# A change to a kernel

A Trainium2 kernel in raw Bass. Each change is traced through the code before it is run; then its result is given, and at the end why.

## The inputs

From the reference program:

~~~python
D_MODEL = 1024
BATCH = 1
SEQ = 1024
DEPTH = 1
DEC_BATCH = 8
DEC_SEQ = 4
PAST_LEN = 1024
PAGE_SIZE = 128
D_MIX = D_MODEL
M_HEADS = 4
M_HEAD_DIM = D_MIX // 2 // M_HEADS
D_M = M_HEADS * M_HEAD_DIM
M_CHUNK = 64
CONV_W = 4
N_HEADS = 8
N_HEAD_DIM = (D_MIX - D_M) // N_HEADS
D_N = N_HEADS * N_HEAD_DIM
KV_HEADS = 2
GQA = N_HEADS // KV_HEADS
D_CMP = 16
L_CMP = 2 * D_CMP
L_SEL = 64
TOP_N = 16
WINDOW = 512
Q_BLOCK = 128
SEL_RATIO = L_SEL // D_CMP
SLC_W = tuple([1.0] + [2.0] * (SEL_RATIO - 1) + [1.0])
ROT_DIM = N_HEAD_DIM // 4
ROPE_THETA = 500000.0
NORM_EPS = 1e-6
NEG = -1e30
FORCE = 1e4
KV_W = 2 * KV_HEADS * N_HEAD_DIM
SPLITS = (D_M, D_M, D_M, D_M, D_M, M_HEADS, M_HEADS, D_N, KV_W, KV_W, KV_W, 3 * N_HEADS, D_N)
D_IN = sum(SPLITS)
kernel_name = 'hymba_mlstm_nsa_decode_step'
_drawn_inputs = setup_inputs
def setup_inputs(seed: int = 0) -> dict:
    key = jax.random.key(seed)
    ks = jax.random.split(key, 24)
    f32 = jnp.float32
    n_pages = PAST_LEN // PAGE_SIZE
    n_used = DEC_BATCH * n_pages
    n_pool = n_used + max(n_used // 4, 1)
    win_buf = min(WINDOW, PAST_LEN)
    kvw = (2, KV_HEADS, N_HEAD_DIM)
    def nrm(k, shape, s=1.0):
        return s * jax.random.normal(k, shape, f32)
    page_table = jax.random.permutation(ks[9], n_pool)[:n_used].reshape(DEC_BATCH, n_pages).astype(jnp.int32)
    return {
        'x_prompt': nrm(ks[0], (BATCH, SEQ, D_MODEL)),
        'x_sample': nrm(ks[1], (DEC_BATCH, DEC_SEQ, D_MODEL)),
        'cache_kv_cmp': nrm(ks[2], (DEPTH, n_pool, PAGE_SIZE) + kvw),
        'cache_kv_sel': nrm(ks[3], (DEPTH, n_pool, PAGE_SIZE) + kvw),
        'cache_kv_win': nrm(ks[4], (DEPTH, DEC_BATCH, win_buf) + kvw),
        'state_conv': nrm(ks[5], (DEPTH, DEC_BATCH, CONV_W - 1, 2 * D_M)),
        'state_C': nrm(ks[6], (DEPTH, DEC_BATCH, M_HEADS, M_HEAD_DIM, M_HEAD_DIM), 0.05),
        'state_n': nrm(ks[7], (DEPTH, DEC_BATCH, M_HEADS, M_HEAD_DIM), 0.2),
        'state_m': nrm(ks[8], (DEPTH, DEC_BATCH, M_HEADS)),
        'page_table': page_table,
        'g_pre': 1.0 + nrm(ks[10], (DEPTH, D_MODEL), 0.05),
        'w_in': nrm(ks[11], (DEPTH, D_MODEL, D_IN), D_MODEL ** -0.5),
        'b_igate': nrm(ks[12], (DEPTH, M_HEADS), 0.1),
        'b_fgate': jnp.linspace(3.0, 6.0, M_HEADS, dtype=f32)[None, :] + nrm(ks[13], (DEPTH, M_HEADS), 0.1),
        'w_conv': nrm(ks[14], (DEPTH, CONV_W, 2 * D_M), CONV_W ** -0.5),
        'b_conv': nrm(ks[15], (DEPTH, 2 * D_M), 0.02),
        'w_cmp': nrm(ks[16], (DEPTH, 2, L_CMP, N_HEAD_DIM, N_HEAD_DIM), (L_CMP * N_HEAD_DIM) ** -0.5),
        'pe_cmp': nrm(ks[17], (DEPTH, 2, L_CMP, N_HEAD_DIM), 0.5),
        'w_out': nrm(ks[18], (DEPTH, D_MIX, D_MODEL), D_MIX ** -0.5),
        'g_post': 1.0 + nrm(ks[19], (DEPTH, D_MODEL), 0.05),
    }
def setup_inputs(seed=0):
    import zlib
    import numpy as np
    out = dict(_drawn_inputs(seed))
    spreads = {}
    factors = {}
    for name, (base, spread) in spreads.items():
        noise = np.random.default_rng([zlib.crc32(name.encode()), seed]).standard_normal(out[name].shape)
        drawn = base * np.exp(spread * noise) if base else spread * noise
        out[name] = jnp.asarray(drawn.astype(out[name].dtype))
    for name, factor in factors.items():
        out[name] = (out[name] * factor).astype(out[name].dtype)
    return out
~~~

## The kernel

This version passes the check below. Parts that the changes do not touch are left out, as marked.

~~~python
import math
from contextlib import ExitStack
import numpy as np
import concourse.bass as bass
from concourse import mybir
F32 = mybir.dt.float32
BF16 = mybir.dt.bfloat16
I32 = mybir.dt.int32
ALU = mybir.AluOpType
ACT = mybir.ActivationFunctionType
AX = mybir.AxisListType
P = 128
D = 1024
KC = D // P
T = 1024
NT = T // P
SB, ST = 8, 4
# ... lines 18 to 21 left out
NH, ND, KVH = 8, 64, 2
GQ = NH // KVH
# ... lines 24 to 26 left out
DCMP, LCMP = 16, 32
# ... lines 28 to 56 left out
K_ID = 0
# ... lines 58 to 139 left out
def build(nc, I, O):
    ctx = ExitStack()
    with ctx:
        ctx.enter_context(nc.allow_non_contiguous_dma(reason="small parameter rows"))
# ... lines 144 to 146 left out
        ident = cst[:, K_ID:K_ID + P]
# ... lines 148 to 155 left out
        WR = sb("WR", [P, 2 * KC * 512])
# ... lines 157 to 159 left out
        VV = sb("VV", [P, NT * MH * (MD + 1)])
# ... lines 161 to 164 left out
        MT = sb("MT", [P, 5136])
        PS = ctx.enter_context(nc.psum_tensor("PS", [P, 8 * 512], F32))
        def bank(b, n=1):
            return PS[:, b * 512:(b + n) * 512]
# ... lines 169 to 250 left out
        cm = VV[:, 0:4096].rearrange("p (s a x) -> p s a x", s=2, a=4)
        cx = MT[:, 0:2048].rearrange("p (c h s n) -> p c h s n", c=2, h=KVH, s=8)
# ... lines 253 to 324 left out
        slot = lambda b: b % 4 if b < 7 else 0
        cms = [x.rearrange("p (a x) -> p a x", a=4) for x in (WR[:, 0:2048], WR[:, 2048:4096], WR[:, 4096:6144], pairs3)]
# ... lines 327 to 392 left out
        cm_in = sem("cm_in")
        cm_sorted = sem("cm_sorted")
        cx_turned = sem("cx_turned")
        cx_ready = sem("cx_ready")
        cmp_done = sem("cmp_done")
# ... lines 398 to 456 left out
        cm_s_in = [sem(f"cm_s_in{n}") for n in range(4)]
# ... lines 458 to 478 left out
        pair_bank = lambda q, ch: (4 if q else 1) + ch % 2
# ... lines 480 to 487 left out
        OUT_ORDER = [(0, h, c) for h in range(2) for c in range(6)] + [(0, h, c) for h in range(2) for c in (6, 7)] \
# ... lines 489 to 526 left out
        def _(sp):
# ... lines 528 to 535 left out
            def load_w(g):
# ... lines 537 to 539 left out
                if name in ("q_n", "z_n"):
                    dst = wr[:, g % 2, :].rearrange("p (k g h d) -> p k g h d", k=KC, g=GQ, h=KVH)
                    src = w[:, :, c0:c0 + width].rearrange("p k (h g d) -> p k h g d", h=KVH, g=GQ)
                    for k in range(KC):
                        for h in range(KVH):
                            sp.dma_start(dst[:, k, :, h, :], src[:, k, h, :, :]).then_inc(w_in_s[g % 2], 16)
# ... lines 546 to 550 left out
            sp.dma_start(ident, I["consts"][:, K_ID:K_ID + P]).then_inc(x_in[0], 16)
# ... lines 552 to 574 left out
            sp.dma_start(O["s_kv_win"][0, :, 0:WIN - ST, :, :, :].rearrange("b t x h d -> b (t x h d)"),
                         I["cache_kv_win"][0, :, ST:WIN, :, :, :].rearrange("b t x h d -> b (t x h d)")).then_inc(win_copied, 16)
            def store_mlstm():
                sp.wait_ge(gates_in, 3)
                sp.dma_start(O["p_m"].rearrange("l b h -> h (l b)"), mlast[0:MH, :]).then_inc(outs_done, 16)
                sp.wait_ge(pc_ready, 1)
                for j in range(8):
                    sp.dma_start(O["p_conv"].rearrange("l b w c -> (l b w) c")[:, j * P:(j + 1) * P],
                                 pconv_t[3 * j:3 * j + 3, :]).then_inc(outs_done, 16)
                sp.wait_ge(fin_ready, 1)
                sp.dma_start(O["p_C"].rearrange("l b h v k -> v (l b h) k"), rm.rearrange("p (h k) -> p h k", h=MH)).then_inc(state_stored, 16)
                sp.dma_start(O["p_n"].rearrange("l b h k -> (l b h) k"), ctn[0:MH, :]).then_inc(outs_done, 16)
            store_sample(0)
            for g in range(NG):
                if g == 8:
                    store_mlstm()
                    sp.wait_ge(m3_done, NT)
                    sp.wait_ge(state_stored, 16)
                    sp.dma_start(pe_rows, I["pe_cmp"].rearrange("l c (s r) d -> (l c s) (r d)", r=2)).then_inc(pe_in, 16)
# ... lines 594 to 601 stand in the diff
                        sp.dma_start(O["p_kv_cmp"].rearrange("l b t a h d -> (l b t) (a h d)")[i * P:(i + 1) * P, :],
                                     stage_kv[:, i % 2, :]).then_inc(stored_kv[i % 2], 16)
                if g in (6, 7):
                    for i in range(NT):
                        sp.wait_ge(kv_rot, (g - 6) * NT + i + 1)
                        if g == 6:
                            dst = O["p_kv_sel"].rearrange("l b t a h d -> (l b t) (a h d)")[i * P:(i + 1) * P, :]
                            sp.dma_start(dst, kvn[:, i, 0:KV]).then_inc(stored_rot, 16)
                        elif i >= NT - WB:
                            r = i - (NT - WB)
                            dst = O["p_kv_win"].rearrange("l b t a h d -> (l b t) (a h d)")[r * P:(r + 1) * P, :]
                            sp.dma_start(dst, kvn[:, i, KV:2 * KV]).then_inc(stored_rot, 16)
                if g + 1 in SLOTS:
                    store_sample(g + 1)
                if g + 2 < NG:
                    load_w(g + 2)
                if g == 5:
                    for c in range(2):
                        for f in range(2):
                            src = I["w_cmp"][0, c, f * DCMP:(f + 1) * DCMP, :, :].rearrange("(s r) d e -> (r d) s e", r=2)
                            sp.dma_start(wc[:, c, :, f, :], src).then_inc(wc_in, 16)
            def page(b, n):
                return sp.value_load(table[0:1, b * NPG + n:b * NPG + n + 1], min_val=0, max_val=I["cache_kv_cmp"].shape[1] - 1)
            def load_cmp(b):
                if b >= 4:
# ... lines 627 to 633 stand in the diff
                        src = I["cache_kv_sel"][0, bass.ds(held[j][n], 1), :, :, :, :]
                        sp.dma_start(pages[j][:, n, :], src.rearrange("o p x h d -> (o p) (x h d)")).then_inc(page_in, 16)
            def load_half(x, landed):
                for j in range(4):
                    for n in range(NPG):
                        src = I["cache_kv_sel"][0, bass.ds(held[4 + j][n], 1), :, x, :, :].rearrange("o p h d -> (o p) (h d)")
                        sp.dma_start(pages[j][:, n, x * P:(x + 1) * P], src).then_inc(landed, 16)
            def load_windows(g, js):
                for j in js:
                    src = I["cache_kv_win"][0, 4 * g + j, :, :, :, :].rearrange("(n p) x h d -> p n (x h d)", p=P)
                    sp.dma_start(wpages[:, j, :, :], src).then_inc(wpage_in, 16)
            def load_wo(c):
                for h in range(KVH):
                    r = DM + (h * GQ + c - 4) * ND
                    sp.dma_start(wo[h * ND:(h + 1) * ND, c, :], I["w_out"][0, r:r + ND, :]).then_inc(wo_late, 16)
            def store_state(h):
                sp.wait_ge(cn_ready, h + 1)
                sp.dma_start(O["s_C"][:, :, h, :, :].rearrange("l b v k -> v (l b) k"), c_all[h]).then_inc(c_in[h], 16)
# ... lines 652 to 673 left out
                sp.dma_start(c_all[h], I["state_C"][:, :, h, :, :].rearrange("l b v k -> v (l b) k")).then_inc(c_in[h], 16)
            load_cmp(6)
            load_pages((3, 1))
            load_cmp(7)
            sp.wait_ge(s_rot, 3)
            for name, k, c0 in (("s_kv_cmp", 7, 0), ("s_kv_sel", 7, KV)):
                sp.dma_start(O[name].rearrange("l b t x h d -> (l b t) (x h d)"), us[:, k, c0:c0 + KV]).then_inc(s_outs, 16)
            for b in range(SB):
                sp.dma_start(O["s_kv_win"][0, b, WIN - ST:WIN, :, :, :].rearrange("t x h d -> t (x h d)"),
                             us[b * ST:(b + 1) * ST, 8, 0:KV]).then_inc(s_outs, 16)
            sp.wait_ge(qk_rows_ready, 1)
            for b in range(SB):
                sp.dma_start(O["s_conv"][0, b, :, :], MT[b * ST + 1:(b + 1) * ST, 512:1536]).then_inc(s_outs, 16)
            sp.wait_ge(f_dve, 5)
            sp.dma_start(O["s_m"].rearrange("l b h -> h (l b)"), m0[0:MH, :]).then_inc(s_outs, 16)
            sp.dma_start(O["s_n"].rearrange("l b h k -> (l b) (h k)"), n_new[0:SB, :]).then_inc(s_outs, 16)
            store_state(0)
            store_state(1)
            sp.wait_ge(cx_turned, 4 * SB)
            load_windows(0, (0, 1))
            store_state(2)
            for h in range(2):
                sp.wait_ge(c_in[h], 2 * 16)
            load_pages((0,))
            store_state(3)
            sp.wait_ge(s_outs, 20 * 16)
            sp.dma_start(gpost, I["g_post"].partition_broadcast(P)).then_inc(gp_in, 16)
            for h in range(2, MH):
                sp.wait_ge(c_in[h], 2 * 16)
            load_pages((2,))
            sp.wait_ge(cx_turned, 4 * (SB + 1))
            load_windows(0, (2, 3))
            sp.wait_ge(cmp_done, 2 * SB + 1)
            load_wo(6)
            sp.wait_ge(cmp_done, 2 * (SB + 1))
            load_wo(7)
            sp.wait_ge(num_done, MH)
            for i in range(2):
                sp.dma_start(xr[:, i, :], xf[i * P:(i + 1) * P, :]).then_inc(xr_in[i], 16)
            for j in range(4):
                r, c = slice(j * NS, (j + 1) * NS), slice(j * 256, (j + 1) * 256)
                sp.dma_start(gpost_s[r, :], I["g_post"][:, c].partition_broadcast(NS)).then_inc(gp_in, 16)
                sp.dma_start(xr_s[r, :], xs[:, c]).then_inc(gp_in, 16)
            held = {b: [page(b, n) for n in range(NPG)] for b in range(4, SB)}
            sp.wait_ge(kb_turned, 8)
            load_half(0, page_in)
            sp.wait_ge(g_pe, GPE(0, "pv0"))
            load_half(1, v_in)
            sp.wait_ge(g_pe, GPE(0, "pv1"))
            load_windows(1, range(4))
            sp.wait_ge(ys_dve, 1)
            for j in range(4):
                sp.dma_start(O["y_sample"].rearrange("b t d -> (b t) d")[:, j * 256:(j + 1) * 256], yr_s[j * NS:(j + 1) * NS, :])\
# ... lines 727 to 737 left out
        def _(pool):
# ... lines 739 to 757 left out
            nc.gpsimd.memset(vct_bd, 0.0).then_inc(blocks_zeroed, 1)
            def rotate(x, trig, heads, tmp, rows=P):
                c = trig[0:rows, 0:HALF].unsqueeze(1).unsqueeze(1).broadcast_to([rows, heads, 2, HALF])
                s = trig[0:rows, HALF:2 * HALF].unsqueeze(1).unsqueeze(1).broadcast_to([rows, heads, 2, HALF])
                a = tmp[0:rows, 0:16 * heads].rearrange("p (h a d) -> p h a d", h=heads, a=2)
                b = tmp[0:rows, 16 * heads:32 * heads].rearrange("p (h a d) -> p h a d", h=heads, a=2)
                link(nc.gpsimd.tensor_tensor(a, x, c, ALU.mult))
                link(nc.gpsimd.tensor_tensor(b, x, s, ALU.mult))
                link(nc.gpsimd.tensor_tensor(x[:, :, 0, :], a[:, :, 0, :], b[:, :, 1, :], ALU.subtract))
                return nc.gpsimd.tensor_tensor(x[:, :, 1, :], a[:, :, 1, :], b[:, :, 0, :], ALU.add)
            trig = cst[:, K_ROPE:K_END].rearrange("p (i c) -> p i c", c=2 * HALF)
            for g in (6, 7):
                for i in range(NT):
                    pool.wait_ge(evac_act, evacuated(first_tile(g) + i, "act"))
                    if g + i > 6:
                        pool.wait_ge(kv_rot, (g - 6) * NT + i)
# ... lines 774 to 782 stand in the diff
                ins.then_inc(cm_sorted, 1)
            sort_pairs(0, cm[:, 0, :, :], cm[:, 1, :, :])
            for i in range(NT):
                pool.wait_ge(q_turned, i + 1)
                if i:
                    pool.wait_ge(proj_done, ALL)
                    pool.wait_ge(q_rot, i)
                x = qn[:, i, :].rearrange("p (h x) -> p h x", h=NH)[:, :, 0:2 * HALF].rearrange("p h (a d) -> p h a d", a=2)
                rotate(x, trig[:, i, :], NH, rq if i else rq0).then_inc(q_rot, 1)
                if i == 0:
                    pool.wait_ge(kt_turned, 4)
                    pool.wait_ge(stored_rot, (NT + WB) * 16)
                    link(nc.gpsimd.memset(mask_blocks[:, 0:13, :], 0.0))
                    for n, c in ((7, K_CAUSAL), (8, K_OLD), (12, K_CAUSAL)):
                        ins = nc.gpsimd.tensor_copy(mask_blocks[:, n, :], masks[:, c:c + P])
                    ins.then_inc(blocks_zeroed, 1)
                pool.wait_ge(sum8_ready, i + 1)
                pool.wait_ge(pc_exp, i + 1)
                p8 = pc.rearrange("p (h n) -> p h n", h=NH)
                s8 = sum8 if i else sum0
                nc.gpsimd.tensor_tensor(p8, p8, s8.unsqueeze(2).broadcast_to([P, NH, NCMP]), ALU.mult).then_inc(pc_scaled, 1)
# ... lines 804 to 810 stand in the diff
                ins.then_inc(cm_sorted, 1)
            pool.wait_ge(qr_turned, NT)
            sort_sample(0)
            sort_sample(1)
            pool.wait_ge(on_ready, NT)
            nc.gpsimd.memset(XT[:, 3968:3968 + SB * P], 0.0).then_inc(blocks_zeroed, 1)
            sort_sample(2)
            nc.gpsimd.memset(gr, 0.0)
            nc.gpsimd.memset(ga_s, 0.0)
            nc.gpsimd.memset(qbd_raw, 0.0)
            nc.gpsimd.memset(qblk, 0.0)
            nc.gpsimd.memset(qbd_rot, 0.0).then_inc(f_zero, 1)
            sort_sample(3)
            pool.wait_ge(us_in, 2 * 16)
            strig = trig[:, NT, :]
            pool.wait_ge(f_pe, 1)
# ... lines 827 to 837 left out
        def _(act):
# ... lines 839 to 851 left out
            for i in range(NT + 1):
                rows = P if i < NT else NS
                act.wait_ge(x_in[i], 16 if i else 2 * 16)
                link(nc.scalar.activation(xsq[0:rows, :], xa[i][0:rows, :], ACT.Square,
                                          accum_out=ssum[0:rows, i:i + 1]))
                nc.scalar.activation(rstd[0:rows, i:i + 1], ssum[0:rows, i:i + 1], ACT.Sqrt,
                                     scale=1.0 / D, bias=eps_col[0:rows, :]).then_inc(ss_ready, 1)
            def evac_sample(n, k):
# ... lines 860 to 864 left out
                nc.scalar.activation(stage_s[0:r, m % 2, :], bank(4 + n % 4)[0:r, 0:P], ACT.Copy)\
                    .then_inc(evac_act, 1)
            act.wait_ge(zeros_ready, ZEROS)
            def take_third(u, third):
# ... lines 869 to 872 left out
                ins = nc.scalar.activation(raw[:, u % 2, 3 + t:3 + t + w], b[:, 0:w], ACT.Copy)
                if third == 2:
                    ins = nc.scalar.activation(sqk[:, u, :], b[:, w:THIRD], ACT.Copy)
# ... lines 876 to 882 left out
            for j in range(4):
                nc.scalar.activation(by_tile(raw_rows, j), by_bank(bank(0, 2)[32 * j:32 * j + 2 * MH, :]), ACT.Copy)
# ... lines 885 to 888 left out
            for n, c in enumerate((MROW_I, MROW_F)):
                nc.scalar.activation(stage_s[0:NS, 0, c:c + MH], bank(2)[0:NS, n * MH:(n + 1) * MH], ACT.Copy)
            nc.scalar.activation(stage_s[0:NS, 0, MROW_G:MROW_G + 3 * NH], bank(2)[0:NS, 2 * MH:32], ACT.Copy).then_inc(gate_rows, 1)
# ... lines 892 to 914 left out
            def conv_tanh(u):
                act.wait_ge(conv_done, u + 1)
                dst = (qt if u < 4 else kt)[:, u % 4, :]
                nc.scalar.activation(dst, acc[:, u % 2, :], ACT.Tanh).then_inc(tanh_done, 1)
# ... lines 919 to 945 left out
            for n in range(first_tile(5), first_tile(8)):
# ... lines 947 to 950 left out
                else:
                    act.wait_ge(proj_done, n + 1)
                    if g == 5:
                        nc.scalar.activation(qn[:, i, :], b, ACT.Copy, scale=ND ** -0.5).then_inc(evac_act, 1)
                    elif g == 6:
                        if i >= 2:
                            act.wait_ge(stored_kv[i % 2], i // 2 * 16)
                        nc.scalar.activation(stage_kv[:, i % 2, :], b[:, 0:KV], ACT.Copy)
                        nc.scalar.activation(kvn[:, i, 0:KV], b[:, KV:2 * KV], ACT.Copy).then_inc(evac_act, 1)
                    else:
                        nc.scalar.activation(kvn[:, i, KV:2 * KV], b[:, 0:KV], ACT.Copy).then_inc(evac_act, 1)
                if mstep(n):
                    stage, c = mstep(n)
                    if stage == 0:
                        act.wait_ge(rm_ready, c + 1)
                        for h in range(MH):
                            ins = nc.scalar.activation(dmat[:, h * P:(h + 1) * P], rm[:, h * P:(h + 1) * P], ACT.Exp,
                                                       bias=gcol[:, c, 0, h:h + 1])
                        ins.then_inc(d_ready, 1)
                    elif stage == 1:
                        if c + 1 < NT:
                            load_rows(c + 1)
                    elif stage == 2:
                        act.wait_ge(m3_done, c + 1)
                        nc.scalar.activation(qt[:, :, c * P:(c + 1) * P],
# ... lines 976 to 987 stand in the diff
                if part == 0:
                    act.wait_ge(q_turned, i + 1)
                    nc.scalar.activation(qraw_of(i), bank(aux_bank(i, part)), ACT.Copy).then_inc(qraw_ready, 1)
                elif part == 1:
                    act.wait_ge(sc_read, i + 1)
                    nc.scalar.activation(pc, sc, ACT.Exp).then_inc(pc_exp, 1)
                elif part == 2:
                    act.wait_ge(qr_turned, i + 1)
                    ins = nc.scalar.activation(qz_of(i), bank(aux_bank(i, part)).rearrange("p (g t) -> p g t", g=GQ), ACT.Copy)
                    ins.then_inc(qz_ready, 1)
                else:
                    act.wait_ge(pct_turned, i + 1)
                    if i:
                        act.wait_ge(oc_done, i)
                    nc.scalar.activation(ptc, bank(7), ACT.Copy).then_inc(ptc_ready, 1)
            act.wait_ge(h_ready, NT)
            for r in range(TILES[8]):
# ... lines 1005 to 1012 left out
                if r == 3:
                    act.wait_ge(state_stored, 16)
                    take_pairs(0, (0, 1), cx)
                if r == 4:
                    take_pairs(0, (2, 3), cx)
# ... lines 1018 to 1031 left out
            def take_turned(p, h):
# ... lines 1033 to 1036 left out
                for j in range(0, nb, 4):
                    n, y = min(4, nb - j), turn_count[2 * p + h] + j // 4
                    act.wait_ge(p_turned, y + 1)
                    nc.scalar.activation(pt[q % 2][:, h, j:j + n, g % 2 * P:(g % 2 + 1) * P],
                                         bank(4 + y % 2)[:, 0:n * P].rearrange("p (k t) -> p k t", k=n), ACT.Copy)\
# ... lines 1042 to 1065 left out
            nc.scalar.activation(krep, qks[:, 4:8, :].unsqueeze(2).broadcast_to([P, MH, 2, NS]), ACT.Copy)
            nc.scalar.activation(gsig[0:NS, :], us[:, 0, MROW_G:MROW_G + 24], ACT.Tanh, scale=0.5).then_inc(f_act, 1)
            act.wait_ge(qk_rows_turned, 1)
            nc.scalar.activation(us[:, 1, :], bank(2)[0:NS, :], ACT.Copy)
            nc.scalar.activation(us[:, 2, :], bank(3)[0:NS, :], ACT.Copy).then_inc(qk_rows_ready, 1)
            take_sample(3, (0, 1))
            act.wait_ge(f_dve, 1)
            rows = row8.rearrange("p (a x) -> p a x", a=8)[0:MH, :, :]
            link(nc.scalar.activation(rows[:, 2, :], rows[:, 2, :], ACT.Exp))
            nc.scalar.activation(rows[:, 3, :], rows[:, 2, :], ACT.Ln, bias=1.0).then_inc(f_act, 1)
# ... lines 1076 to 1079 left out
            nc.scalar.activation(gr[32:32 + MH, 0:NS], rows[:, 2, :], ACT.Exp)
            nc.scalar.activation(gr[64:64 + MH, 0:NS], rows[:, 5, :], ACT.Exp, scale=-1.0)
            nc.scalar.activation(ga_s[32:32 + MH, :].rearrange("p (r t) -> p r t", r=2),
                                 rows[:, 7, :].unsqueeze(1).broadcast_to([MH, 2, NS]), ACT.Exp, bias=lns_col[0:MH, :])
# ... lines 1084 to 1086 left out
            def spread_q(dst, src):
                for h in range(KVH):
                    r = slice(h * ND, (h + 1) * ND)
                    d = dst[r, :].rearrange("p (b h t g) -> p h g b t", b=SB, h=KVH, t=ST)[:, h, :, :, :]
                    s_ = src[r, :].rearrange("p (g b t) -> p g b t", g=GQ, b=SB)
                    for g in range(GQ):
                        nc.scalar.activation(d[:, g, :, :], s_[:, g, :, :], ACT.Copy, scale=ND ** -0.5)
# ... lines 1094 to 1096 left out
            nc.scalar.activation(kn_t, bank(3)[:, 384:384 + 2 * NS], ACT.Copy).then_inc(f_act, 1)
# ... lines 1098 to 1110 left out
            def take_numerators(h):
                act.wait_ge(num_done, h + 1)
                nc.scalar.activation(num_s, bank(7)[:, 0:P], ACT.Copy).then_inc(f_act, 1)
            for h in range(MH):
                for half in range(2):
                    act.wait_ge(c_turned, 2 * h + half + 1)
                    if h >= 2 and half == 0:
                        act.wait_ge(num_done, h - 1)
                    nc.scalar.activation(cts[h % 2][:, 4 * half:4 * half + 4, :],
                                         bank(2 + half).rearrange("p (b k) -> p b k", b=4), ACT.Copy).then_inc(ct_ready, 1)
# ... lines 1121 to 1132 left out
            def square(n):
                i, half = divmod(n, 2)
                if half == 0 and i:
# ... lines 1136 to 1140 left out
                nc.scalar.activation(ysq, bank(2 + 3 * half), ACT.Square, accum_out=yss[:, i % 2 * 2 + half:i % 2 * 2 + half + 1])\
                    .then_inc(y_sq, 1)
                if half and i:
# ... lines 1144 to 1147 left out
            def store(i):
                for n, c in enumerate([slice(0, D)] if i + 1 < NT else [slice(0, 512), slice(512, D)]):
                    act.wait_ge(y_ready, i + 1 + n)
                    act.dma_start(O["y_prompt"][0, i * P:(i + 1) * P, c], yr[:, i % 2, c]).then_inc(y_stored[i % 2], 16)
# ... lines 1152 to 1157 left out
            for g in range(2):
                for src, what, c, step in ((scs[:, 0:P], "cmp_max", c_cmp, "cmp"), (ps_[0], "max0", c_br[0], "new"),
# ... lines 1160 to 1162 left out
                    nc.scalar.activation(src, src, ACT.Exp, bias=c[:, 0:1], accum_out=c[:, 1:2]).then_inc(g_act, 1)
# ... lines 1164 to 1173 left out
        def _(dve):
# ... lines 1175 to 1183 left out
            def turn_in(i):
                dve.wait_ge(x_turned, i + 2)
                for half in range(2 if i < NT else 1):
                    rows = 64 if i < NT else NS
                    b = bank(i % 2 * 2 + half)[:, 0:KC * rows].rearrange("p (k t) -> p k t", k=KC)
                    g = par[:, 0:KC].unsqueeze(2).broadcast_to([P, KC, rows])
                    t = i * P + half * 64
                    ins = nc.vector.tensor_tensor(xt[:, :, t:t + rows], b, g, ALU.mult)
                ins.then_inc(xt_ready, 1)
            def scale_in(i):
                rows = P if i < NT else NS
                dve.wait_ge(ss_ready, i + 1)
                link(nc.vector.reciprocal(rstd[0:rows, i:i + 1], rstd[0:rows, i:i + 1]))
                nc.vector.tensor_scalar(xa[i][0:rows, :], xa[i][0:rows, :], rstd[0:rows, i:i + 1], None,
# ... lines 1198 to 1256 left out
            def gate_columns():
                for half in range(2):
                    dve.wait_ge(gcols_turned, half + 1)
                    src = bank(half).rearrange("p (c a x) -> p c a x", c=4, a=4)[:, :, 0:3, 0:MH]
                    nc.vector.tensor_copy(gcol[:, 4 * half:4 * half + 4, :, :], src).then_inc(gcols_ready, 1)
# ... lines 1262 to 1288 left out
            for c in range(NT):
                ts = slice(c * P, (c + 1) * P)
# ... lines 1291 to 1356 left out
            def sum_blocks(q, c, out):
                tmp, b = ctmp_k if q else ctmp, bank(cmp_bank(q, c))
                dve.wait_ge(cb_ready, 1)
                dve.wait_ge(cmp_done, 2 * q + c + 1)
                if c and q:
                    dve.wait_ge(vc_turned, q)
                for h in range(KVH):
                    r, n = slice(h * ND, (h + 1) * ND), h * NCMP
# ... lines 1365 to 1446 left out
            def take_outputs(i):
                dve.wait_ge(pv_done, 4 * (i + 1))
                tt = slice(i * P, (i + 1) * P)
# ... lines 1450 to 1481 left out
            rows = row8.rearrange("p (a x) -> p a x", a=8)[0:MH, :, :]
            b4 = lambda x: x.rearrange("p (b t) -> p b t", b=SB)
            link(ts_(rows[:, 0, :], bank(7)[MROW_I:MROW_I + MH, 0:NS], bias_i[0:MH, :], None, op0=ALU.add))
            link(nc.vector.tensor_copy(rows[:, 1, :], bank(7)[MROW_F:MROW_F + MH, 0:NS]))
            link(ts_(rows[:, 1, :], rows[:, 1, :], bias_f[0:MH, :], None, op0=ALU.add))
            stt(rows[:, 2, :], rows[:, 1, :], -1.0, rows[:, 1, :], op0=ALU.mult, op1=ALU.min).then_inc(f_dve, 1)
# ... lines 1488 to 1496 left out
            fl_s, b_s, m_s, a_s, r_s = rows[:, 3, :], rows[:, 4, :], rows[:, 5, :], rows[:, 6, :], rows[:, 7, :]
            link(stt(fl_s, rows[:, 1, :], 0.0, fl_s, op0=ALU.min, op1=ALU.subtract))
# ... lines 1499 to 1502 left out
            for t in range(ST):
                link(tt(b4(m_s)[:, :, t], b4(fl_s)[:, :, t], b4(m_s)[:, :, t - 1] if t else m0[0:MH, :], ALU.add))
                link(tt(b4(m_s)[:, :, t], b4(m_s)[:, :, t], b4(rows[:, 0, :])[:, :, t], ALU.max))
            link(tt(a_s, rows[:, 0, :], b_s, ALU.subtract))
# ... lines 1507 to 1510 left out
            link(tt(b4(rows[:, 2, :]), b4(r_s), bc4(m0[0:MH, :]), ALU.add))
# ... lines 1512 to 1590 left out
            def scale_rows(n):
                i, half = divmod(n, 2)
                if n == 0:
                    dve.wait_ge(gp_in, 9 * 16)
                if half == 0 and i >= 2:
                    dve.wait_ge(y_stored[i % 2], i // 2 * 16)
                dve.wait_ge(y_sq, n + 1)
                if half:
                    s1 = yss[:, i % 2 * 2:i % 2 * 2 + 2]
                    tt(s1[:, 0:1], s1[:, 0:1], s1[:, 1:2], ALU.add).then_inc(y_sum, 1)
                c = slice(half * 512, half * 512 + 512)
                tt(yr[:, i % 2, c], bank(2 + 3 * half), gpost[:, c], ALU.mult).then_inc(y_tmp, 1)
                if half == 0 and i:
                    finish_rows(i - 1)
            def finish_rows(i):
# ... lines 1606 to 1610 left out
                for c in [slice(0, D)] if i + 1 < NT else [slice(0, 512), slice(512, D)]:
# ... lines 1612 to 1617 left out
            for g in range(2):
# ... lines 1619 to 1704 left out
                for h in range(KVH):
                    r = slice(h * ND, (h + 1) * ND)
                    src = bank(7)[0:ND, 0:P].rearrange("p (j h t g) -> p h g j t", j=4, h=KVH, t=ST)[:, h, :, :, :]
                    n = slice(g * 16, g * 16 + 16)
                    ins = tt(an_s[r, :, n].rearrange("p g (j t) -> p g j t", j=4), src,
# ... lines 1710 to 1719 left out
        def _(pe):
            mm = nc.tensor.matmul
            def turn_x(i):
                rows = 64 if i < NT else NS
# ... lines 1724 to 1726 left out
                for k in range(KC):
                    for half in range(2 if i < NT else 1):
                        r = slice(64 * half, 64 * half + rows)
                        ins = nc.tensor.transpose(bank(i % 2 * 2 + half)[:, k * rows:(k + 1) * rows],
                                                  xa[i][r, k * P:(k + 1) * P], ident[r, r])
# ... lines 1732 to 1739 left out
            nc.tensor.transpose(bank(4)[:, 0:48], par_rows[0:48, :], ident[0:48, 0:48]).then_inc(x_turned, 1)
# ... lines 1741 to 1763 left out
            def gate_columns():
                pe.wait_ge(gates_exp, 2)
                pe.wait_ge(gates_in, 4)
                for c in range(NT):
                    ins = nc.tensor.transpose(bank(c // 4)[:, c % 4 * P:(c % 4 + 1) * P], g4[:, c * P:(c + 1) * P], ident)
                    if c % 4 == 3:
                        ins.then_inc(gcols_turned, 1)
                for h in range(MH):
                    mm(bank(2)[:, h * NT:(h + 1) * NT], ident[:, h:h + 1].to_broadcast([P, P]), dec_rows, start=True, stop=True)
                for i in range(NT):
                    ins = nc.tensor.transpose(bank(2)[:, 64 + 32 * i:96 + 32 * i], gt_rows[:, i * P:(i + 1) * P], ident[32:64, 32:64])
                ins.then_inc(gcols_turned, 1)
            def step(stage, c):
                ts = slice(c * P, (c + 1) * P)
                hs = lambda h: slice(h * P, (h + 1) * P)
                if stage == 0:
# ... lines 1780 to 1785 left out
                    for h in range(MH):
                        nc.tensor.transpose(bank(2)[:, hs(h)], kt[:, h, ts], ident)
# ... lines 1788 to 1790 left out
                elif stage == 1:
# ... lines 1792 to 1798 left out
                    for h in range(MH):
                        dst = bank(2 + h // 2)[:, h % 2 * 129:h % 2 * 129 + 129]
                        ins = mm(dst, wt[:, hs(h)], vv[:, c, h, :], start=True, stop=c == 0)
                        if c:
                            ins = mm(dst, qi[:, hs(h)], ct[:, c % 2, h, :], start=False, stop=True)
                    ins.then_inc(m2_done, 1)
                else:
                    pe.wait_ge(h_ready, c + 1)
                    for h in range(MH):
                        ins = nc.tensor.transpose(bank(0)[:, hs(h)], an[:, hs(h)], ident)
                    ins.then_inc(m3_done, 1)
            def turn_keys(m):
                n = KT_ORDER[m]
                if m == 0:
                    pe.wait_ge(kv_rot, 2 * NT)
                    pe.wait_ge(pc_ready, 1)
                    pe.wait_ge(h_ready, NT)
                    pe.wait_ge(cx_ready, 3)
                if m == 1:
                    pe.wait_ge(cx_ready, 4)
                if m == 3:
                    pe.wait_ge(kt_ready, 2)
                for k in range(4):
# ... lines 1822 to 1835 stand in the diff
                    pe.wait_ge(f_dve, 6)
                elif q:
                    pe.wait_ge(cmp_ready, 2 * q)
                for c in cs:
                    pe.wait_ge(cx_ready, 4 * q + 2 * c + 2)
                    if c and 0 < q < SB:
                        pe.wait_ge(vc_ready, q)
                    for s in range(8):
                        ins = mm(bank(cmp_bank(q, c))[:, 0:2 * NCMP], wc[:, c, s, :, :].rearrange("p f e -> p (f e)"), cx[:, c, :, s, :],
                                 start=s == 0, stop=s == 7)
                    ins.then_inc(cmp_done, 1)
            def turn_values(q):
                pe.wait_ge(cmp_ready, 2 * q + 2)
                if q:
                    pe.wait_ge(vc_ready, q)
                nc.tensor.transpose(bank(1)[:, P:2 * P], vct_bd, ident).then_inc(vc_turned, 1)
            idb = masks[:, K_ID:K_ID + P]
            def aux(i, part):
                if part == 0:
                    if i:
                        pe.wait_ge(ptc_ready, i)
                    for g in range(GQ):
                        ins = nc.tensor.transpose(bank(aux_bank(i, part))[:, g * P:(g + 1) * P], qn[:, i, g * P:(g + 1) * P], ident)
# ... lines 1859 to 1868 left out
                elif part == 2:
# ... lines 1870 to 1872 left out
                    for g in range(GQ):
                        ins = nc.tensor.transpose(bank(aux_bank(i, part))[:, g * P:(g + 1) * P], qn[:, i, g * P:(g + 1) * P], ident)
                    ins.then_inc(qr_turned, 1)
                else:
                    pe.wait_ge(pc_scaled, i + 1)
                    pe.wait_ge(qz_ready, i + 1)
                    for g in range(GQ):
                        ins = nc.tensor.transpose(bank(aux_bank(i, part))[:, g * P:(g + 1) * P], pc[:, g * P:(g + 1) * P], ident)
                    ins.then_inc(pct_turned, 1)
            for g, (name, c0, width) in enumerate(GROUPS):
# ... lines 1883 to 1887 left out
                if g == 8:
                    pe.wait_ge(c_ready, NT)
                    for h in range(MH):
                        nc.tensor.transpose(bank(1)[:, h * P:(h + 1) * P], ct[:, NT % 2, h, 0:MD], ident)
                    nc.tensor.transpose(bank(2)[0:MH, 0:P], ct[:, NT % 2, :, MD], ident)
                    nc.tensor.transpose(bank(2)[0:24, P:2 * P], pconv, ident).then_inc(fin_turned, 1)
                for r in range(TILES[g]):
# ... lines 1895 to 1923 left out
                    if g == 8:
                        if r == 2:
                            pe.wait_ge(pe_in, 2 * 16)
                            pe.wait_ge(hm_ready, NT)
                            for k in range(8):
                                nc.tensor.transpose(bank(0)[:, P + 24 * k:P + 24 * k + 24], conv_rows[:, k * P:(k + 1) * P],
                                                    ident[0:24, 0:24])
                            nc.tensor.transpose(bank(0)[:, 0:32], pe_rows, ident[0:32, 0:32]).then_inc(pe_turned, 1)
                        if r == 3:
                            pe.wait_ge(pc_ready, 1)
                            turn_pairs(0, cm[:, 1, :, :], (0, 1))
                        if r == 4:
                            turn_pairs(0, cm[:, 1, :, :], (2, 3))
# ... lines 1937 to 1943 left out
                        if r == 7:
                            pe.wait_ge(cb_ready, 1)
                            products(0, cx, (0,))
                        if r == 8:
                            pe.wait_ge(kt_ready, 1)
                            products(0, cx, (1,))
# ... lines 1950 to 1958 left out
            def scores(p):
# ... lines 1960 to 1962 left out
                for j in range(0, nb, 4):
                    n = min(4, nb - j)
                    for h in range(KVH):
# ... lines 1966 to 1969 left out
                        r = slice(h * ND, (h + 1) * ND)
# ... lines 1971 to 1974 left out
            def turn_weights(p, h):
                nb = pair(p)[4]
                pe.wait_ge(p_scaled, 2 * p + h + 1)
                for j in range(0, nb, 4):
# ... lines 1979 to 1981 left out
                    for k in range(n):
                        ins = nc.tensor.transpose(bank(4 + y % 2)[:, k * P:(k + 1) * P], weights(p, h)[:, (j + k) * P:(j + k + 1) * P], ident)
                    ins.then_inc(p_turned, 1)
            def values(q, half):
                i, br, g, k0, nb = pair(2 * q)
                if half == 0:
                    pe.wait_ge(pt_ready, turn_count[4 * q + 4])
                mid = (nb + 1) // 2
                x = slice(g * P, (g + 2) * P)
                for k in range(mid) if half == 0 else range(mid, nb):
# ... lines 1992 to 2006 left out
                for n in range(scored_by(p - 1) + 1 if p else 2, scored_by(p) + 1):
                    scores(n)
                turn_weights(p, 0)
                if p % PAIRS == 2:
                    pe.wait_ge(ptc_ready, i + 1)
                    if i:
                        pe.wait_ge(on_ready, i)
                    mm(bank(6), vc_bd, ptc, start=True, stop=False, skip_group_check=True).then_inc(oc_done, 1)
                if p >= 2:
                    values(p // 2 - 1, p % 2)
                turn_weights(p, 1)
                if i + 1 < NT and p % PAIRS in AUX:
                    aux(i + 1, AUX.index(p % PAIRS))
            for half in range(2):
                values(2 * NT * 2 - 1, half)
# ... lines 2022 to 2032 stand in the diff
            sample_products(1, (1,))
            pe.wait_ge(us_in, 2 * 16)
            pe.wait_ge(st_in, 4 * 16)
            pe.wait_ge(on_ready, NT)
            pe.wait_ge(oc_done, NT)
            for k in range(8):
                ins = tr(bank(2 + k // 4)[0:NS, k % 4 * P:(k % 4 + 1) * P], sqk[:, k, :], ident)
            ins.then_inc(qk_rows_turned, 1)
            tr(bank(7)[:, 0:NS], us[:, 0, 0:P], id32)
            for k in range(4):
                ins = tr(bank(7)[:, 32 + k * NS:32 + (k + 1) * NS], us[:, 6, k * P:(k + 1) * P], id32)
            ins.then_inc(f_pe, 1)
            turn_sample(3, (0, 1))
            turn_values(1)
            sample_products(2, (0,))
            turn_sample(3, (2, 3))
            sample_products(2, (1,))
            turn_sample(4, (0, 1))
# ... lines 2051 to 2061 left out
            turn_sample(4, (2, 3))
# ... lines 2063 to 2067 left out
            tr(bank(7)[0:2 * NS, 0:P], ga_s, ident)
            tr(bank(7)[0:SB, P:P + MH], gr[0:MH, NS:NS + SB], ident[0:MH, 0:MH])
            tr(bank(7)[:, 160:160 + NS], n_rows[0:NS, :], id32)
            for h in range(MH):
                tr(bank(3)[0:2 * NS, h * P:(h + 1) * P], krep[:, h, :, :].rearrange("p r t -> p (r t)"), ident)
# ... lines 2073 to 2075 left out
            turn_sample(5, (0, 1))
            turn_values(3)
            sample_products(4, (0,))
            turn_sample(5, (2, 3))
# ... lines 2080 to 2082 left out
            turn_sample(6, (0, 1))
# ... lines 2084 to 2090 left out
            for h in range(MH):
# ... lines 2092 to 2094 left out
                for b in range(SB):
                    ins = tr(bank(2 + b // 4)[:, b % 4 * P:(b % 4 + 1) * P], c_all[h][:, b, :], ident)
# ... lines 2097 to 2104 left out
                for r in range(2):
                    rr = slice(r * NS, (r + 1) * NS)
# ... lines 2107 to 2114 left out
                turn_sample(6 + (h + 1) // 2, (2 * ((h + 1) % 2), 2 * ((h + 1) % 2) + 1))
# ... lines 2116 to 2120 left out
            turn_sample(8, (2, 3))
# ... lines 2122 to 2126 left out
            def fill(n):
                for m in range(filled[0], filled[0] + n):
                    i, half, c = OUT_ORDER[m]
# ... lines 2130 to 2135 left out
                    ins = mm(bank(2 + 3 * half), (qt if c < 4 else kt)[:, c % 4, i * P:(i + 1) * P],
                             wo[:, c, half * 512:half * 512 + 512], start=c == 0, stop=c == KC - 1)
# ... lines 2138 to 2140 left out
            rows_j = lambda j: slice(32 * j, 32 * j + 32)
            for g in range(2):
                q_cols = lambda j: slice((4 * g + j) * 32, (4 * g + j) * 32 + 32)
# ... lines 2144 to 2147 left out
                def keys(u):
# ... lines 2149 to 2154 left out
                    src = wpages[:, j, :, :] if br else pages[j]
# ... lines 2156 to 2158 left out
                    for n in range(4):
                        ins = tr(bank(4)[:, n * P:(n + 1) * P], src[:, (0 if br else 4 * q) + n, 0:P], ident)
# ... lines 2161 to 2188 left out
                step("ct", tr(bank(7)[:, 0:P], scs[:, 0:P], ident))
# ... lines 2190 to 2207 left out
                for n in range(NPG):
                    tr(bank(n // 4)[:, n % 4 * P:(n % 4 + 1) * P], ps_[0][:, n * P:(n + 1) * P], ident)
                step("pt0", tr(bank(7)[0:NS, 0:P], ps_[0][:, PAST:PAST + NS], ident))
                pe.wait_ge(g_dve, GDVE(g, "p1"))
                for n in range(4):
                    tr(bank(4)[:, n * P:(n + 1) * P], ps_[1][:, n * P:(n + 1) * P], ident)
                step("pt1", tr(bank(3)[0:NS, 0:P], ps_[1][:, WIN:WIN + NS], ident))
                for br in range(2):
                    nt = 4 if br else NPG
                    src = [wpages[:, j, :, :] for j in range(4)] if br else pages
# ... lines 2218 to 2220 left out
                    for n in range(nt):
                        for j in range(4):
                            mm(bank(6)[rows_j(j), 0:P], pts[br][:, n, 32 * j:32 * j + 32], src[j][:, n, P:2 * P], start=False,
# ... lines 2224 to 2227 left out
                step("o", tr(bank(7)[0:ND, 0:P], o_s, ident))
# ... lines 2229 to 2243 left out
_OUTS = [("y_prompt", (1, T, D)), ("y_sample", (SB, ST, D)),
         ("p_kv_cmp", (1, 1, T, 2, KVH, ND)), ("p_kv_sel", (1, 1, T, 2, KVH, ND)), ("p_kv_win", (1, 1, WIN, 2, KVH, ND)),
# ... lines 2246 to 2253 left out
    arrays, ins, outs = {}, {}, {}
# ... lines 2255 to 2257 left out
        ins[name] = nc.dram_tensor(f"in_{name}", a.shape, mybir.dt.from_np(a.dtype), kind="ExternalInput").ap()
    for name, a in zip(("consts", "sample_consts"), tables):
        arrays[f"in_{name}"] = a
        ins[name] = nc.dram_tensor(f"in_{name}", a.shape, F32, kind="ExternalInput").ap()
# ... lines 2262 to 2266 left out
~~~

## The check

Each version is built for the chip and then run in the instruction-level simulator with its race detector on. The run must end, and the outputs must be finite and agree with the reference within bounds. A version can fail by a data race, a semaphore race, a deadlock, NaN or inf, wrong values, a read of memory that it has not written, or a refusal by the build. The simulator fills memory that was never written with NaN and refuses most reads of bytes that still belong to an earlier tile. The race detector takes semaphore waits and drains, with what follows from them, as order. Queue order serves between TensorE's matmuls and transposes, except in the row-tile case below; on another engine it does not order a compute instruction's write after an earlier compute instruction's read, whatever the distance. It also counts as data races, when nothing orders them, two engines on one PSUM bank and 32-partition quadrant, reads included; two matmuls from different row tiles of one tiling mode into one bank and quadrant; and two Pool instructions in which different Q7 cores both read or both write the same 16 partitions, the cores being counted from each operand's start partition. A wait on an engine's compute instruction covers its earlier compute instructions. Most reads of SBUF or PSUM bytes last written under another tensor's name are refused, padding included.

## Change 1, to the kernel above

~~~diff
--- before.py
+++ after.py
@@ -594,8 +594,9 @@
                     sp.dma_start(conv_rows, I["state_conv"].rearrange("l b w c -> (l b w) c")).then_inc(pe_in, 16)
                     for n in range(2):
                         sp.wait_ge(stored_kv[n], NT // 2 * 16)
-                    sp.dma_start(cm[:, 0, :, :], O["p_kv_cmp"].rearrange("l b (a p r) x h d -> p (l b a) (r x h d)", p=P, r=2))\
-                        .then_inc(cm_in, 16)
+                    rows = O["p_kv_cmp"].rearrange("l b (x a p r) k h d -> x p (l b a) (r k h d)", x=2, a=4, p=64)
+                    for x in range(2):
+                        sp.dma_start(cm[64 * x:64 * x + 64, 0, :, :], rows[x]).then_inc(cm_in, 16)
                 if g == 6:
                     for i in range(NT):
                         sp.wait_ge(evac_act, evacuated(first_tile(g) + i, "act"))
@@ -627,7 +628,7 @@
                     sp.wait_ge(cm_sorted, b - 4 + 2 if b < 7 else 4 + 2)
                 for n in range(NPG):
                     src = I["cache_kv_cmp"][0, bass.ds(held[b][n] if b >= 6 else page(b, n), 1), :, :, :, :].rearrange("o (p r) x h d -> (o p) (r x h d)", r=2)
-                    sp.dma_start(cms[slot(b)][n % 2 * 64:n % 2 * 64 + 64, n // 2, :], src).then_inc(cm_s_in[slot(b)], 16)
+                    sp.dma_start(cms[slot(b)][n // 4 * 64:n // 4 * 64 + 64, n % 4, :], src).then_inc(cm_s_in[slot(b)], 16)
             def load_pages(js):
                 for j in js:
                     for n in range(NPG):
@@ -774,9 +775,9 @@
                     x = kvn[:, i, (g - 6) * KV:(g - 6) * KV + P].rearrange("p (h x) -> p h x", h=KVH)[:, :, 0:2 * HALF]
                     rotate(x.rearrange("p h (a d) -> p h a d", a=2), trig[:, i, :], KVH, rtmp).then_inc(kv_rot, 1)
             def sort_pairs(q, src, dst):
-                pool.wait_ge(cm_in, 16)
+                pool.wait_ge(cm_in, 2 * 16)
                 if q:
-                    pool.wait_ge(cx_turned, 4 * q)
+                    pool.wait_ge(cx_turned, 2 * q)
                 for a in range(4):
                     ins = nc.gpsimd.tensor_copy(dst[:, a, :].rearrange("p (c r d) -> p c r d", c=4, r=2),
                                                 src[:, a, :].rearrange("p (r c d) -> p c r d", c=4, r=2))
@@ -804,7 +805,7 @@
             def sort_sample(b):
                 pool.wait_ge(cm_s_in[slot(b)], (b // 4 + 1 if b < 7 else 3) * NPG * 16)
                 if b >= 2:
-                    pool.wait_ge(cx_turned, 4 * b)
+                    pool.wait_ge(cx_turned, 2 * b)
                 for a in range(4):
                     ins = nc.gpsimd.tensor_copy(sorted_slot[b % 2][:, a, :].rearrange("p (c r d) -> p c r d", c=4, r=2),
                                                 cms[slot(b)][:, a, :].rearrange("p (r c d) -> p c r d", c=4, r=2))
@@ -976,12 +977,14 @@
                                              bank(0).rearrange("p (h t) -> p h t", h=MH), ACT.Copy, scale=0.25)\
                             .then_inc(hm_ready, 1)
             def take_pairs(q, chs, cx):
-                for ch in chs:
-                    act.wait_ge(cx_turned, 4 * q + ch + 1)
-                    if q > 2 and ch % 2 == 0:
-                        act.wait_ge(cmp_done, 2 * (q - 2) + ch // 2 + 1)
-                    nc.scalar.activation(cx[:, ch // 2, ch % 2, :, :], bank(pair_bank(q, ch)).rearrange("p (n s) -> p s n", s=8), ACT.Copy)\
-                        .then_inc(cx_ready, 1)
+                for c in sorted({ch // 2 for ch in chs}):
+                    act.wait_ge(cx_turned, 2 * q + c + 1)
+                    if q > 2:
+                        act.wait_ge(cmp_done, 2 * (q - 2) + c + 1)
+                    for half in range(2):
+                        dst = cx[:, c, :, :, half * 32:half * 32 + 32]
+                        src = bank(pair_bank(q, half)).rearrange("p (h n s) -> p h s n", h=2, s=8)
+                        nc.scalar.activation(dst, src, ACT.Copy).then_inc(cx_ready, 1)
             def take_sample(q, chs=range(4)):
                 take_pairs(q, chs, cxs[(q + 1) % 2])
             def aux_act(i, part):
@@ -1822,14 +1825,17 @@
                     i = n % 2 * 4 + k
                     ins = nc.tensor.transpose(bank(KT_BANKS[m])[:, k * P:(k + 1) * P], kvn[:, i, n // 2 * KV:n // 2 * KV + P], ident)
                 ins.then_inc(kt_turned, 1)
-            def turn_pairs(q, src, chs=range(4)):
+            def turn_pairs(q, src, chs):
                 pe.wait_ge(cm_sorted, q + 1)
+                if 4 * q + chs[0]:
+                    pe.wait_ge(cx_ready, 4 * q + chs[0])
                 for ch in chs:
-                    if 4 * q + ch >= 2:
-                        pe.wait_ge(cx_ready, 4 * q + ch - 1)
                     for a in range(4):
-                        ins = nc.tensor.transpose(bank(pair_bank(q, ch))[:, a * P:(a + 1) * P], src[:, a, ch * P:(ch + 1) * P], ident)
-                    ins.then_inc(cx_turned, 1)
+                        for half in range(2):
+                            r = slice(64 * half, 64 * half + 64)
+                            c = (ch % 2 * 4 + a) * 64
+                            ins = nc.tensor.transpose(bank(pair_bank(q, half))[:, c:c + 64], src[r, a, ch * P:(ch + 1) * P], ident[r, r])
+                ins.then_inc(cx_turned, 1)
             def products(q, cx, cs=range(2)):
                 if q == SB:
                     pe.wait_ge(cn_ready, MH)
@@ -2022,11 +2028,12 @@
             tr = nc.tensor.transpose
             id32 = ident[0:NS, 0:NS]
             pe.wait_ge(s_max, NT * PAIRS * 2)
-            def turn_sample(q, chs=range(4)):
+            def turn_sample(q, chs):
                 turn_pairs(q, sorted_slot[(q + 1) % 2], chs)
             def sample_products(q, cs=(0, 1)):
                 products(q, cxs[(q + 1) % 2], cs)
-            turn_sample(1)
+            turn_sample(1, (0, 1))
+            turn_sample(1, (2, 3))
             turn_sample(2, (0, 1))
             sample_products(1, (0,))
             turn_sample(2, (2, 3))
~~~

### Trace

1. Hunks in order.
- SP, p_kv_cmp reload: one DMA becomes two, 64 partitions each into `cm[64*x:64*x+64, 0]`; `cm_in` now reaches 32.
- SP, `load_cmp`: page n goes to half `n // 4`, column block `n % 4`, of `cms[slot(b)]`; `cm_s_in` unchanged.
- Pool, `sort_pairs`: waits `cm_in` 32, and `cx_turned` `2 * q`.
- Pool, `sort_sample`: waits `cx_turned` `2 * b`.
- ACT, `take_pairs`: loops over c, one `cx_turned` step per c, two copies, banks `pair_bank(q, half)`, two `cx_ready` steps per c.
- PE, `turn_pairs`: 16 transposes of 64 rows per call, one `cx_turned` increment per call instead of one per ch.
- PE, `turn_sample`: `chs` has no default; `turn_sample(1)` is split into two calls.

2. The p_kv_cmp reload. T = 1024 = x 2 · a 4 · p 64 · r 2, so `rows[x]` is [64, 4, 512], matching `cm[64*x:64*x+64, 0, :, :]` of shape [64, 4, 512]. Token pair index = x·256 + a·64 + p. The preceding `stored_kv` waits (`NT // 2 * 16` each) still stand before both DMAs. Two DMAs at 16 each give 32, and `pool.wait_ge(cm_in, 2 * 16)` asks for the total, so no partial sum can satisfy it. The only printed reader of `cm_in` is that line.

3. The page loads. Page n holds 64 pairs; pair index n·64 + p = (n//4)·256 + (n%4)·64 + p. Page 0 goes to half 0 block 0, page 3 to half 0 block 3, page 7 to half 1 block 3. All eight (half, block) cells are covered once, and each slot still gets 8·16 counts. This agrees with step 2's layout.

4. Bank layout in `turn_pairs`. For ch, a, half the output is `bank(pair_bank(q, half))[:, c:c+64]` with c = (ch%2·4 + a)·64. For chs (0, 1): ch 0 fills 0..255, ch 1 fills 256..511, so a bank is exactly full. For (2, 3) the same offsets repeat. Within a bank the index is h·256 + a·64 + p = h·256 + n·8 + s, with n up to 31. ACT reads `"p (h n s) -> p h s n"` with h=2, s=8 and writes `cx[:, c, :, :, half*32:half*32+32]`: [P, 2, 8, 32] on both sides. The n index is half·32 + n, i.e. global pair index / 8. Values are consistent.

5. Do the two row tiles meet in one bank? half 0 takes rows 0..63 with `ident[0:64, 0:64]`, half 1 takes rows 64..127 with `ident[64:128, 64:128]`. `pair_bank(q, half)` gives 1 and 2 for q = 0, 4 and 5 otherwise. Different row tiles always write different banks, which is what the Trainium skill's PSUM page needs. The transposes of one half stay in one row tile and in queue order.

6. Reuse of the banks. `turn_pairs` waits `cx_ready >= 4q + chs[0]`. For q=0 (0, 1): nothing, and none needed from earlier pairs. For (2, 3): 2, both halves of c = 0 read. For q=1 (0, 1): 4, all of q=0. For q=8 (2, 3): 34. ACT raises `cx_ready` 2 per c, 4 per q, so those values are reached and mean both banks are read. `products` waits 4q + 2c + 2: c=0 gives both halves of c=0, c=1 gives both of c=1. `turn_keys` waits 3 and then 4 on `cx_ready`: count 3 is now half 0 of c=1, bank 1, and 4 is half 1, bank 2, the same banks that ch 2 and ch 3 had before.

7. `cx` overwrite: for q > 2, `cmp_done >= 2(q-2) + c + 1`. For q=3, c=0: 3, i.e. product c=0 of q=1, which read the same `cxs` slot. Closed by that wait.

8. ACT's `cx_turned` waits. `take_pairs(0, (0, 1), cx)` waits 1, (2, 3) waits 2; q=8, c=1 waits 18. Each `turn_pairs` call has two chs, so it increments once; calls per q are two: r == 3 and r == 4 for q=0, then the `turn_sample` pairs. `turn_sample(6 + (h + 1) // 2, (2 * ((h + 1) % 2), …))` for h=0..3 gives 6(2,3), 7(0,1), 7(2,3), 8(0,1), followed by `turn_sample(8, (2, 3))`. So after q the count is 2(q+1): 2, 4, …, 18. The last value ever is 18.

9. Sorting slots: sample b overwrites `sorted_slot[b % 2]`, last read by q = b-1, complete at 2·(b-1+1) = 2b. `sort_sample(2)` waits 4, b=7 waits 14. The wait matches the new count.

10. Who else waits on `cx_turned`? Two printed SP lines are outside every hunk: after `store_state(1)`, `sp.wait_ge(cx_turned, 4 * SB)` = 32, and later `sp.wait_ge(cx_turned, 4 * (SB + 1))` = 36. Could another increment lift it? In the old code turn_pairs gave 4 per q, 36 over q=0..8, and ACT's old waits `4 * q + ch + 1` counted precisely that, leaving no room for a foreign increment. With one increment per call the ceiling is 18 by step 8. Thus 32 is never met.

11. Consequence: the SP queue stops at that line. Behind it stand `load_windows(0, (0, 1))`, `store_state(2)`, `load_pages((0,))`, the `gpost` load and the `y_sample` stores. PE's keys and the ACT and DVE tails need those loads (`gp_in` is awaited for `9 * 16` in `scale_rows`), so they stall too. The run cannot end on any schedule.

12. Does anything fail earlier? New operands: transposes of [64, 128] with a [64, 64] identity at matching start partitions, fp32 into PSUM; ACT reads PSUM and writes SBUF; DMA shapes are at most three dims. Legal. `turn_x` uses the same `ident[r, r]` form. ACT against PE on banks 1/2 and 4/5: one increment after all 16 transposes, sitting on the last; TensorE matmuls complete in program order by the Trainium skill's TensorE page, so both banks are written when ACT reads. No race is seen there. Left-out lines may hold further `cx_turned` waits, which could only add to the stall.

13. Weighing: data layout, banks and the rescaled Pool, ACT and PE waits all agree. The SP waits kept at 32 and 36 exceed the new maximum of 18, certain on every schedule. The forecast is a hang of SP at `sp.wait_ge(cx_turned, 4 * SB)`.

Verdict before the run: it deadlocks (chance of passing: 3 in 100).

### Result

The version deadlocked.

~~~text
DeadlockException: Deadlock detected!
simulate(): machine quiescent with 48 timeline(s) still parked — deadlock:
  core 0 I-10216: parked on SemWait { wait: SyncWait { sync_type: semaphore, id: 242, ant_name: Some("page_in"), wait_mode: sem_ge_imm, wait_value: Some(512), wait_reg: None }, receive_overhead_ns: 29 }
  core 0 I-10725: parked on SemWait { wait: SyncWait { sync_type: semaphore, id: 96, ant_name: Some("barrier_Pool_Activation_PE_DVE_SP_gather"), wait_mode: sem_ge_imm, wait_value: Some(4), wait_reg: None }, receive_overhead_ns: 8 }
  core 0 I-1533: parked on SemWait { wait: SyncWait { sync_type: semaphore, id: 171, ant_name: S
~~~

## Trying a fix

Step 10 found it: `cx_turned` ends at 18, while SP waits for 32 and then 36. The message's `page_in` wait for 512 follows: `load_pages((3, 1))` supplies 256, and pages 0 and 2 stand behind SP. Both waits need two counts per q.

~~~diff
--- before.py
+++ after.py
@@ -691,5 +691,5 @@
             store_state(0)
             store_state(1)
-            sp.wait_ge(cx_turned, 4 * SB)
+            sp.wait_ge(cx_turned, 2 * SB)
             load_windows(0, (0, 1))
             store_state(2)
@@ -703,5 +703,5 @@
                 sp.wait_ge(c_in[h], 2 * 16)
             load_pages((2,))
-            sp.wait_ge(cx_turned, 4 * (SB + 1))
+            sp.wait_ge(cx_turned, 2 * (SB + 1))
             load_windows(0, (2, 3))
             sp.wait_ge(cmp_done, 2 * SB + 1)
~~~

Counts 16 and 18 mark the end of all transposes of q = 7 and q = 8, the same points that 32 and 36 marked before, so the loads behind them keep their order and can now be issued. Every printed `cx_turned` wait is then rescaled. The remaining risk is a stale wait in a left-out line, or a race or wrong value in the decode tail that the deadlock hid. Both look unlikely. Chance of passing: 90 in 100.

The patched version passed the check.

The run confirms that the counts 16 and 18 let SP go on and the program end, and that layout, bank use and reuse hold in the simulator; the patched version was not run on a chip. The patch cures the fault: both waits stand for the same points as before the change, so no order is added, and no overlap or part of the change is given up. The printed lines show no further place to mend.

## Why change 1 failed

A wait above the last value that a semaphore ever reaches never ends, whatever the schedule. The rule comes from the code. Before the change, four increments per q made SP's two values exactly the totals after q = 7 and after q = 8, so both were reached. A chip would hang too: the Trainium skill's page on debugging hangs names unsatisfiable semaphore waits as a cause (not run).

The trace in hindsight. The forecast was right. Step 10 decided it: it carried step 8's ceiling to the waits outside the hunks. Step 11's consequence agrees with the message. Step 12 left unseen `cx_turned` waits open; the patched version shows that none of them needed changing for the check, and bears out in the simulator the layout, bank and reuse reasoning of steps 2 to 9.

To carry over. When a change alters how often a semaphore is incremented, recompute its final count and compare it with every wait on that semaphore on every engine, including the waits outside the diff.
